# A change to a kernel

A Trainium2 kernel in raw Bass. Each change is traced through the code before it is run; then its result is given, and at the end why.

## The inputs

From the reference program:

~~~python
D_MODEL = 1024
BATCH = 1
SEQ = 512
DEPTH = 2
GRID_W = 64
MIX_WIDTH = 2 * D_MODEL
FOURIER_WIDTH = MIX_WIDTH // 2
N_FOURIER_GROUPS = 4
FOURIER_GROUP = FOURIER_WIDTH // N_FOURIER_GROUPS
ATTN_WIDTH = MIX_WIDTH - FOURIER_WIDTH
HEAD_DIM = 128
N_Q_HEADS = ATTN_WIDTH // HEAD_DIM
N_KV_HEADS = 2
Q_PER_KV = N_Q_HEADS // N_KV_HEADS
KV_WIDTH = N_KV_HEADS * HEAD_DIM
Q_BLOCK = 128
ROPE_THETA = 10000.0
ROPE_AXIS_DIM = HEAD_DIM // 2
RNN_WIDTH = MIX_WIDTH
N_RNN_BLOCKS = 16
RNN_BLOCK = RNN_WIDTH // N_RNN_BLOCKS
CONV_WIDTH = 4
CONV_LEFT = 2
RG_LRU_C = 8.0
NORM_EPS = 1e-6
EVEN_IN_WIDTH = 2 * FOURIER_WIDTH + ATTN_WIDTH + 2 * KV_WIDTH + ATTN_WIDTH
EVEN_SPLITS = (FOURIER_WIDTH,
               2 * FOURIER_WIDTH,
               2 * FOURIER_WIDTH + ATTN_WIDTH,
               2 * FOURIER_WIDTH + ATTN_WIDTH + KV_WIDTH,
               2 * FOURIER_WIDTH + ATTN_WIDTH + 2 * KV_WIDTH)
DEPTH_2 = 1
CHUNK = 64
EPS = 1e-6
GDN_HEADS = 8
GDN_DK = 128
def setup_inputs(seed=0):
    out = dict(first_inputs(seed))
    for name, value in second_inputs(seed + 1).items():
        if name != "x":
            out[name + "_2"] = value
    return out
def setup_inputs(seed=0):
    import zlib
    import numpy as np
    out = dict(_drawn_inputs(seed))
    spreads = {}
    factors = {'q_gain': 8.0,
     'k_gain': 4.675,
     'gate_a_b': 8.0,
     'gate_x_b': 5.785,
     'gdn_out_norm_w_2': 3.96,
     'hgrn_out_norm_w_2': 2.722,
     'norm_xattn_w_2': 5.196,
     'norm_mem_w_2': 5.15,
     'router_group_b_2': 64.0,
     'router_expert_b_2': 30.743,
     'final_norm_w_2': 7.628,
     'norm_ffn_w_2': 8.0}
    for name, (base, spread) in spreads.items():
        noise = np.random.default_rng([zlib.crc32(name.encode()), seed]).standard_normal(out[name].shape)
        drawn = base * np.exp(spread * noise) if base else spread * noise
        out[name] = jnp.asarray(drawn.astype(out[name].dtype))
    for name, factor in factors.items():
        out[name] = (out[name] * factor).astype(out[name].dtype)
    return out
~~~

## The kernel

This version passes the check below. Parts that the changes do not touch are left out, as marked.

~~~python
from contextlib import ExitStack
import numpy as np
import concourse.bass as bass
from concourse import mybir
F32 = mybir.dt.float32
F32R = mybir.dt.float32r
I32 = mybir.dt.int32
U32 = mybir.dt.uint32
ACT = mybir.ActivationFunctionType
ALU = mybir.AluOpType
AX = mybir.AxisListType
P = 128
SEQ = 512
# ... lines 14 to 24 left out
HEADS = 8
QC = 64
HF = P // 2
# ... lines 28 to 68 left out
    same = lambda w: i // w == j // w
# ... lines 70 to 87 left out
def build(nc, io):
# ... lines 89 to 181 left out
    def after(name, n):
        return sem(name), (REUSED[name][1] + n if name in REUSED else n)
    def sem(name):
        if name in REUSED:
            name = REUSED[name][0]
        if name not in sems:
            sems[name] = ctx.enter_context(nc.semaphore(name))
        return sems[name]
# ... lines 190 to 207 left out
    ident, m_le, m_gt, m_addT, m_addS = (masks[:, k] for k in range(5))
# ... lines 209 to 242 left out
    def panel(srcs, evac, nj=4):
# ... lines 244 to 280 left out
    pn = {}
# ... lines 282 to 324 left out
    HC, HS = GROUP // 2, SEQ // 2
# ... lines 326 to 338 left out
    XC = 6
# ... lines 340 to 348 left out
    qkvT = view("qkvT", 3, [P, 3 * HEADS, SEQ])
# ... lines 350 to 358 left out
    gs = [[view(f"gs{e}_{k}", r, [P, 2, P], at=at + 1024 * k) for k in range(8)] for e, (r, at) in enumerate(g_at)]
# ... lines 360 to 365 left out
    u_tok = view("u_tok", 6, [P, NT, HEADS, P])
# ... lines 367 to 409 left out
    both = scratch("both", [P, NT, NE])
    before = scratch("before", [P, NT + 1, NE])
# ... lines 412 to 454 left out
    CONV_W, GATE_AB, GATE_XB, CONV2 = PAR1, PAR1 + 64, PAR1 + 96, PAR2
    SS, RS, DECAY, HALF, LBC, OML, ST, SUMS = 0, 4, 8, 40, 72, 80, 96, 136
# ... lines 457 to 461 left out
    def pcol(c, n=1):
        return par[:, c:c + n]
    def f32(ap):
        return ap.bitcast(F32)
    class Chain:
        def __init__(self, eng, name):
            self.eng, self.sem, self.n = eng, sem(name), 0
        def __call__(self, ins):
            self.n += 1
            ins.then_inc(self.sem, 1)
        def wait(self):
            self.eng.wait_ge(self.sem, self.n)
        def link(self, ins):
            self(ins)
            self.wait()
# ... lines 477 to 488 left out
    apart = {panels[pn["qkv2"][0]]["units"][0]: (view("w_hi_apart", 4, [P, 4, 512], F32R), view("w_lo_apart", 4, [P, 4, 512], F32R, at=8192))}
    def split_to(m):
        return apart[m] if m in apart else (w_hi[m % SPL], w_lo[m % SPL])
    def tall_bank(p, j):
        return psum[4 + 2 * ((p - TALL) % 2) + j]
    def tall_end(p, j=1):
        return panels[p]["done"] + j + 1
# ... lines 496 to 507 left out
    def norm_bank(name, f):
        base = 4 * (pn[{"even": "f_in", "odd": "xr", "mix": "qkv2", "mem": "xk", "x": "xq"}[name]][0] % 2)
# ... lines 510 to 589 left out
    def _(pool):
# ... lines 591 to 621 left out
        for y in (y_dram, y_over):
            for half in range(2):
                load(y[SEQ * half:SEQ * half + SEQ].rearrange("(p r) (k n) -> p (r k) n", p=P, n=D // 4),
                     zeros[:].unsqueeze(1).to_broadcast([P, 4 * NT, D // 4]), "y_zero")
# ... lines 626 to 653 left out
        for f in range(2 * HEADS):
            if f % 2 == 0:
                pool.wait_ge(sem("silu2"), f // 2 + 1)
            if f == HEADS:
                pool.wait_ge(*after("l2_ss", 1))
            pool.tensor_tensor(sq[:, f % HEADS], qkvT[:, f], qkvT[:, f], ALU.mult).then_inc(sem("l2_sq"), 1)
        def part(e, dst, level):
            for r in HALVES:
                ins = pool.tensor_tensor(dst[r], gs[e][2][r, :, r], m_level[level][r].unsqueeze(1).to_broadcast([HF, 2, HF]), ALU.mult)
            return ins
        for n in range(0, 2 * HEADS, 4):
            for e in range(4):
                pool.wait_ge(sem("g_M"), 2 * (n + e) + 2)
# ... lines 667 to 672 stand in the diff
                pool.wait_ge(*after("g_zero", 4))
            for e in range(4):
                part(e, below[e][:, 0], 1).then_inc(sem("g_M32"), 1)
            for e in range(4):
                part(e, below[e][:, 1], 2).then_inc(sem("g_M64"), 1)
            pool.wait_ge(sem("g_M64"), n + 4)
            for e in range(4):
                h, half = (n + e) // 2, e % 2
                q = qkvT[:, h, 256 * half:256 * half + 256].rearrange("p (c j) -> p c j", j=P)
                pool.wait_ge(sem("g_qk"), n + e + 1)
                pool.wait_ge(sem("g_EB"), n + e + 1)
                pool.tensor_tensor(q, q, gs[e][0][:], ALU.mult).then_inc(sem("g_qdec"), 1)
            pool.wait_ge(sem("g_qdec"), n + 4)
            for e in range(4):
# ... lines 687 to 689 left out
                for r in HALVES:
                    pool.tensor_copy(gs[e][7][r, :, r], g_R[e][r]).then_inc(sem("g_Rd"), 1)
# ... lines 692 to 695 left out
        last = panels[pn["br_b"][-1]]
        pool.wait_ge(sem("panel_done"), last["done"] + last["nj"])
# ... lines 698 to 738 left out
    def _(pe):
        stage_n = [0]
        def stage(wait=True):
            stage_n[0] += 1
            if wait:
                together(pe, stage_n[0])
        def gemm_unit(p, ui, act_in, feature, ntok=SEQ, js=None):
# ... lines 746 to 748 left out
            if js is None:
                js = range(pan["nj"])
            if 0 in js:
                pe.wait_ge(sem("lo_done"), m + 1)
            wh, wl = split_to(m)
            for j in js:
# ... lines 755 to 767 left out
                if last_unit:
                    mm.then_inc(sem("panel_done"), 1)
            if not last_unit and pan["nj"] - 1 in js:
                mm.then_inc(sem("unit_used"), 1)
        def banks_free(p):
            if p >= 2:
                old = panels[p - 2]
                pe.wait_ge(sem("evac_act" if old["evac"] == "A" else "evac_dve"), old["at"] + old["nj"])
# ... lines 776 to 786 left out
        def norm(name, after_panels=None):
# ... lines 788 to 791 left out
            for half, p in enumerate(after_panels):
                pe.wait_ge(sem("evac_dve"), panels[p]["at"] + panels[p]["nj"])
# ... lines 794 to 812 left out
        stage(wait=False)
        pe.wait_ge(sem("dft_in"), 16 * 6)
        RE, IM = slice(0, HC + 1), slice(HC + 1, GROUP)
        def channels(g):
            if g == 0:
                done = panels[pn["f_in"][0]]
                pe.wait_ge(sem("evac_act"), done["at"] + done["nj"])
# ... lines 820 to 834 left out
        pe.wait_ge(sem("evac_act"), done["at"] + done["nj"])
# ... lines 836 to 854 left out
        stage(wait=False)
# ... lines 856 to 862 left out
        pe.wait_ge(sem("evac_act"), old["at"] + old["nj"])
# ... lines 864 to 869 left out
        stage(wait=False)
# ... lines 871 to 873 left out
        stage(wait=False)
        for t in range(NT):
            pe.wait_ge(sem("rope_done"), t + 1)
            for hg in range(3):
                i = 3 * t + hg
                if i in (0, 4):
                    done = panels[pn["a_gate"][i // 4]]
                    pe.wait_ge(sem("evac_act"), done["at"] + done["nj"])
# ... lines 882 to 887 left out
        stage(wait=False)
# ... lines 889 to 917 left out
        for i in range(n_i):
# ... lines 919 to 928 left out
            for j in {n_i - 3: (0, 1), n_i - 2: (2,), n_i - 1: (3,)}.get(i, ()):
                pe.wait_ge(sem("at_exp"), n_i - 3 + j)
                gemm_unit(pn["even_out"][0], 0, mix, False, js=(j,))
# ... lines 932 to 934 left out
        stage(wait=False)
# ... lines 936 to 938 left out
        stage(wait=False)
        norm("odd", pn["even_out"])
        stage(wait=False)
        def tall(p, act_in):
            old = panels[p - 2]
            pe.wait_ge(sem("evac_act" if old["evac"] == "A" else "evac_dve"), old["at"] + old["nj"])
# ... lines 945 to 947 left out
            for j in range(2):
                for k in range(KD):
# ... lines 950 to 952 left out
                    for x, (st, mv) in enumerate(((st_h, ah), (st_l, ah), (st_h, al))):
                        mm = pe.matmul(tall_bank(p, j)[:], st, mv, start=k == 0 and x == 0, stop=k == KD - 1 and x == 2)
                mm.then_inc(sem("panel_done"), 1)
        def gates(blk):
            src = panels[pn["xr"][blk // 2]]
            pe.wait_ge(sem("evac_dve"), src["at"] + blk % 2 + 1)
# ... lines 959 to 971 left out
        stage(wait=False)
        def rnn_unit(o, u, js=range(NT)):
            if u == 0:
                if o == 0:
                    last = panels[pn["r_gate"][-1]]
                    pe.wait_ge(sem("evac_act"), last["at"] + last["nj"])
# ... lines 978 to 984 left out
            for j in js:
# ... lines 986 to 991 left out
                if u == 3:
                    mm.then_inc(sem("panel_done"), 1)
# ... lines 994 to 1004 left out
        stage(wait=False)
        for j in (2, 3):
            pe.wait_ge(sem("evac_dve"), panels[pn["odd_out"][1]]["evac_at"][j])
# ... lines 1008 to 1036 left out
        def bank(e, b):
            return psum[2 * e + b]
        def two(e, b, at, f, inc=None):
            for c in range(2):
                mm = pe.matmul(bank(e, b)[:, at + c * P:at + c * P + P], *f(c), start=True, stop=True)
            if inc:
                mm.then_inc(sem(inc), 1)
        def blocks(e, b, at, f, inc=None):
            for c in range(2):
                for r in HALVES:
                    mm = pe.matmul(bank(e, b)[r, at + c * HF:at + c * HF + HF], *f(c, r), start=True, stop=True)
            if inc:
                mm.then_inc(sem(inc), 1)
        def two_T(e, b, at, f, inc=None):
            for c in range(2):
                mm = pe.transpose(bank(e, b)[:, at + c * P:at + c * P + P], f(c), ident)
# ... lines 1053 to 1056 left out
        def tile(n, f, e, c):
            t = 2 * (e % 2) + c
            return qkvT[:, f * HEADS + head(n, e), t * P:t * P + P]
# ... lines 1060 to 1062 left out
        def query_products(n, es):
            for e in es:
                if n:
                    pe.wait_ge(sem("g_uw"), 2 * (n - 4 + e) + 2)
                two(e, 1, 256, lambda c: (tile(n, 1, e, c), tile(n, 0, e, c)), "g_qk")
        def others(n, es):
            for e in es:
                pe.wait_ge(sem("g_M"), 2 * (n + e) + 2)
                blocks(e, 0, 0, lambda c, r: (gs[e][2][r, c, r], ident[r, r]), "g_NT")
        def squares_of(n, es):
            for e in es:
                pe.wait_ge(sem("g_N16"), n + e + 1)
                pe.wait_ge(sem("g_M16"), n + e + 1)
# ... lines 1076 to 1078 left out
        for n, p in enumerate(pn["qkv2"]):
            if n == 11:
                pe.wait_ge(*after("l2_mul", HEADS + 2))
                pe.wait_ge(sem("g_ready"), 1)
                grams(0, (0, 1))
                query_products(0, (0, 1))
# ... lines 1085 to 1087 left out
            if n == 3:
                decays_T()
            if n == 5:
                sums_of_decays()
                square_sums(0)
# ... lines 1093 to 1107 stand in the diff
        for n in range(0, 2 * HEADS, 4):
            if n:
                others(n, EE)
                squares_of(n, EE)
            for e in EE:
# ... lines 1113 to 1118 stand in the diff
                pe.wait_ge(sem("g_4"), n + e + 1)
                pe.wait_ge(sem("g_R2"), n + e + 1)
                blocks(e, 0, P, lambda c, r: (nm16[e][r, 0, c], nm16[e][r, 1, c]))
                blocks(e, 0, 0, lambda c, r: (nm16[e][r, 1, c], g_R[e][r, c]), "g_R4pe")
            for e in EE:
                pe.wait_ge(sem("g_8"), n + e + 1)
# ... lines 1125 to 1132 stand in the diff
                two_T(e, 1, 256, lambda c: tile(n, 2, e, c), "g_kvT")
            for lv in range(2):
                for e in EE:
                    pe.wait_ge(sem(("g_R8", "g_J0")[lv]), n + e + 1)
                    pe.wait_ge(sem(("g_M32", "g_M64")[lv]), n + e + 1)
# ... lines 1138 to 1144 left out
            for e in EE:
                pe.wait_ge(sem("g_J1"), n + e + 1)
                for c in range(2):
                    pe.matmul(bank(e, 0)[UP, c * HF:c * HF + HF], g_R[e][UP, c], ident[UP, UP], start=True, stop=True)
                    mm = pe.matmul(bank(e, 1)[UP, c * HF:c * HF + HF], gs[e][2][LOW, c, UP], g_R[e][LOW, c], start=True, stop=True)
                mm.then_inc(sem("g_TYpe2"), 1)
            for e in EE:
                pe.wait_ge(sem("g_TY2"), n + e + 1)
                pe.wait_ge(*after("g_Y2", n + e + 1))
                for c in range(2):
                    mm = pe.matmul(bank(e, 1)[UP, c * HF:c * HF + HF], nm2[e][UP, 0, c], nm2[e][UP, 1, c], start=True, stop=True)
# ... lines 1156 to 1158 left out
            for e in EE:
                pe.wait_ge(sem("g_J2"), n + e + 1)
                pe.wait_ge(*after("g_Rd", 2 * (n + e) + 2))
                two(e, 1, 0, lambda c: (gs[e][7][:, c], g_vB[e][:, c]))
                two(e, 1, 256, lambda c: (g_kS[e][:, c], gs[e][7][:, c]), "g_uwpe")
            if n + 4 < 2 * HEADS:
                query_products(n + 4, EE)
        stage()
        for t in range(NT):
            s_in = gstate[t % 2]
            ts = slice(t * P, t * P + P)
            if t:
                for h in range(HEADS):
                    if h % 4 == 0:
                        pe.wait_ge(*after("s_new", 2 * (t - 1) + h // 4 + 1))
                    mm = pe.matmul(psum[h // 4][:, (h % 4) * P:(h % 4) * P + P], qkvT[:, HEADS + h, ts], s_in[:, h],
# ... lines 1175 to 1177 left out
            for h in range(HEADS):
# ... lines 1179 to 1183 left out
                if t:
                    pe.matmul(out, qkvT[:, h, ts], s_in[:, h], start=True, stop=False)
# ... lines 1186 to 1188 left out
            if t < NT - 1:
                for h in range(HEADS):
                    mm = pe.matmul(psum[4 + h // 4][:, (h % 4) * P:(h % 4) * P + P], qkvT[:, 2 * HEADS + h, ts], vnew[:, h],
# ... lines 1192 to 1194 left out
        def branch(b, w_panels):
            o = u_tok[:].rearrange("p t h d -> p t (h d)") if b == "a" else hintra[:].rearrange("p t h d -> p t (h d)")
            gate = pn["gate_" + b]
            gemm(gate[0:1], hT, True)
            for half in range(2):
                last = panels[(pn["og_" + b] + gate)[1 + half]]
                pe.wait_ge(sem("evac_act"), last["at"] + last["nj"])
# ... lines 1202 to 1216 left out
        stage(wait=False)
# ... lines 1218 to 1220 left out
        last = panels[pn["i"][-1]]
        pe.wait_ge(sem("evac_act"), last["at"] + last["nj"])
# ... lines 1223 to 1234 left out
        stage(wait=False)
# ... lines 1236 to 1276 left out
        stage(wait=False)
# ... lines 1278 to 1281 left out
        stage(wait=False)
# ... lines 1283 to 1287 left out
        stage(wait=False)
        banks_free(pn["mix_out"][1])
        gemm_unit(pn["mix_out"][1], 0, merged_in, False)
        last = panels[pn["mix_out"][0]]
        pe.wait_ge(sem("evac_dve"), last["at"] + last["nj"])
# ... lines 1293 to 1304 left out
        for half in range(2):
            last = panels[pn["xv"][half]]
            pe.wait_ge(sem("evac_act"), last["at"] + last["nj"])
# ... lines 1308 to 1337 left out
        last = panels[pn["xq"][0]]
        pe.wait_ge(sem("evac_act"), last["at"] + last["nj"])
# ... lines 1340 to 1342 left out
        stage(wait=False)
        for i in range(n_x):
            if i + 3 < n_x:
                xscores(i + 3)
            if i == 0:
                last = panels[pn["xq"][1]]
                pe.wait_ge(sem("evac_act"), last["at"] + last["nj"])
# ... lines 1350 to 1357 left out
            for j in {n_x - 3: (0, 1), n_x - 2: (2,), n_x - 1: (3,)}.get(i, ()):
                pe.wait_ge(*after("xa_exp", n_x - 3 + j))
                gemm_unit(pn["xo"][0], 0, attended, False, js=(j,))
        xattend(XH - 1)
        stage(wait=False)
        gemm_unit(pn["xo"][0], 1, attended, False)
        gemm(pn["xo"][1:2], attended, False)
        stage(wait=False)
# ... lines 1366 to 1372 left out
        for half, p in enumerate(pn["xo"]):
            pe.wait_ge(sem("evac_dve"), panels[p]["at"] + panels[p]["nj"])
# ... lines 1375 to 1495 left out
    def _(act):
        stage_n = [0]
        next_hi = [0]
        def stage(wait=True):
            stage_n[0] += 1
            act.activation(mark_a[0:1, 0:1], mark_a[0:1, 1:2], ACT.Copy).then_inc(sem("act_stage"), 1)
            if wait:
                together(act, stage_n[0])
# ... lines 1504 to 1524 left out
        def read(p, x, evac):
            for j in range(panels[p]["nj"]):
                act.wait_ge(sem("panel_done"), panels[p]["done_at"][j])
                ins = evac(x, j, psum[4 * (p % 2) + j])
                if panels[p]["evac"] == "A":
                    ins.then_inc(sem("evac_act"), 1)
# ... lines 1531 to 1538 left out
        def norm_rows(name, src, tiles=range(NT), added=None):
            for t in tiles:
                if added:
                    act.wait_ge(sem("evac_dve"), panels[added]["evac_at"][t])
                square(name, src, t)
                root(name, t)
        def norm_T(name, g, hi, nt=NT):
            for f in range(KD):
                act.wait_ge(sem("norm_T"), feat_at[name] + (f | 1 if name == "mem" else f) + 1)
                bank = norm_bank(name, f)
                act.activation(hi[:, f], bank, ACT.Copy, scale=pcol(g + f)).then_inc(sem("norm_hi"), 1)
# ... lines 1550 to 1552 left out
        act.activation(pcol(G_EVEN, KD), psum[0][:, 0:KD], ACT.Copy).then_inc(sem("par_done"), 1)
# ... lines 1554 to 1560 left out
        stage(wait=False)
        for k, (r, n, c) in enumerate(((KD, 104 - KD, KD), (0, 128, PAR1), (0, 96, PAR2))):
            act.wait_ge(sem("par_T"), k + 2)
            act.activation(pcol(c, n), psum[5 + k][:, r:r + n], ACT.Copy).then_inc(sem("par_done"), 1)
# ... lines 1565 to 1571 left out
        stage(wait=False)
# ... lines 1573 to 1581 left out
        def qkv_out(x, j, bank):
            for h in range(4 if x < 2 else NKV):
                n = j * (NQ + NKV) + 4 * x + h
                act.activation(squares[n // 32][:, n % 32], bank[:, h * HD:h * HD + HD], ACT.Square, accum_out=col(ST + n))
            return act.activation(q_tok[:, j, x * 512:x * 512 + 512] if x < 2 else kv_tok[:, j], bank[:], ACT.Copy)
# ... lines 1587 to 1590 left out
        stage(wait=False)
# ... lines 1592 to 1598 left out
        stage(wait=False)
# ... lines 1600 to 1628 left out
        stage(wait=False)
        norm_rows("odd", resid, added=pn["even_out"][-1])
        norm_T("odd", G_ODD, hT_hi)
        stage(wait=False)
        def conv_base(i):
            for j in range(2):
# ... lines 1635 to 1637 left out
                act.wait_ge(sem("panel_done"), tall_end(pn["xr"][i], j))
                act.activation(xc[:, f % XC], tall_bank(pn["xr"][i], j)[:], ACT.Identity, scale=pcol(CONV_W + 2 * RB + f),
                               bias=pcol(CONV_B + f)).then_inc(sem("conv_base"), 1)
        def gate_silu(i):
            for j in range(2):
                act.wait_ge(sem("panel_done"), tall_end(pn["r_gate"][i], j))
                act.activation(rgate[:, 2 * i + j], tall_bank(pn["r_gate"][i], j)[:], ACT.Silu).then_inc(sem("evac_act"), 1)
        def sigmoids(blk):
            if blk >= BATCH:
                act.wait_ge(sem("rg_prod"), blk - BATCH + 1)
            for d in range(2):
                it = 2 * blk + d
                for g, dst in enumerate((rr, ri)):
                    act.wait_ge(sem("gate_done"), 2 * it + g + 1)
                    act.activation(dst[:, it % 8], psum[(2 * it + g) % 4][:], ACT.Sigmoid,
                                   bias=pcol((GATE_AB, GATE_XB)[g] + d * RB + blk)).then_inc(sem("gate_sig"), 1)
# ... lines 1654 to 1669 left out
        def rnn_hi(k):
            act.wait_ge(sem("panel_done"), tall_end(pn["r_gate"][-1]))
# ... lines 1672 to 1699 left out
        stage(wait=False)
# ... lines 1701 to 1719 left out
        stage(wait=False)
        for t in range(NT):
            act.wait_ge(sem("evac_dve"), panels[pn["odd_out"][-1]]["evac_at"][t])
# ... lines 1723 to 1729 left out
        def conv2_base(n):
            p = pn["qkv2"][n]
            if n == 0:
                act.wait_ge(*after("h_rows", NT))
            for j in range(2):
                f = 2 * n + j
                act.wait_ge(sem("panel_done"), tall_end(p, j))
                act.activation(qkvT[:, f], tall_bank(p, j)[:], ACT.Copy, scale=pcol(CONV2 + 72 + f)).then_inc(sem("conv2_base"), 1)
        def silu2(n):
            done = panels[pn["qkv2"][n]]
            act.wait_ge(sem("evac_dve"), done["at"] + done["nj"])
            pair = qkvT[:, 2 * n:2 * n + 2]
            act.activation(pair, pair, ACT.Silu).then_inc(sem("silu2"), 1)
# ... lines 1743 to 1749 left out
        def l2_fetch(a):
            act.wait_ge(*after("l2_saved", 32 * a + 32))
            if a:
                act.wait_ge(*after("l2_mul", HEADS))
# ... lines 1754 to 1756 left out
        def gbank(e, b, at=0, n=256):
            return psum[2 * e + b][:, at:at + n].rearrange("p (c j) -> p c j", j=P)
        def halves(e, b, at=0, n=P, r=slice(0, P)):
            w = psum[2 * e + b][r, at:at + n]
            return w.rearrange("p (x c j) -> p x c j", c=2, j=HF) if n == 2 * P else w.rearrange("p (c j) -> p c j", j=HF)
        def decay_rows(n, es):
            for e in es:
                if n:
                    act.wait_ge(sem("g_qdec"), n + e - 3)
                act.activation(gs[e][0][:], u_tok[:, 2 * (e % 2):2 * (e % 2) + 2, (n + e) // 2], ACT.Exp).then_inc(sem("g_EB"), 1)
        def decays(n, es, slot, name):
            for e in es:
                act.wait_ge(*after(name, n + e + 1))
                for c in range(2):
                    k = (2 * (e % 2) + c) * HEADS + (n + e) // 2
                    ins = act.activation(gs[e][slot][:, c], gs[e][slot][:, c], ACT.Exp, bias=col((GG if slot == 1 else CUM) + k),
                                         scale=1.0 if slot == 1 else -1.0)
                ins.then_inc(sem("g_decT" if slot == 1 else "g_dec"), 1)
        m = panels[pn["qkv2"][0]]["units"][0]
        hi_to(m + 2)
        for n in range(3 * HEADS // 2):
# ... lines 1778 to 1780 left out
            if n == 9:
                act.wait_ge(*after("l2_ss", 2))
                act.wait_ge(*after("cum_saved", 16))
                act.dma_start(u_tok[:].rearrange("p t h d -> p (t h) d"),
                              cum_dram.rearrange("(a n) d -> a n d", a=1).to_broadcast([P, NT * HEADS, P])).then_inc(sem("cum_back"), 16)
            if n < 11:
                hi_to(m + n + 3)
                silu2(n)
# ... lines 1789 to 1816 left out
            if n == 10:
                act.wait_ge(*after("cum_back", 16))
                act.activation(col(ELAST, 32).rearrange("p (t h) -> p t h", h=HEADS), u_tok[:, :, :, P - 1], ACT.Exp).then_inc(sem("g_ecum"), 1)
# ... lines 1820 to 1822 left out
        stage(wait=False)
# ... lines 1824 to 1826 left out
        for n in range(0, 2 * HEADS, 4):
# ... lines 1828 to 1830 left out
            if n == 0:
                decays(0, EE, 1, "g_DT")
            for e in EE:
                act.wait_ge(sem("g_4pe"), n + e + 1)
                act.wait_ge(sem("g_R1"), n + e + 1)
                act.activation(nm16[e][:], halves(e, 0, 0, 2 * P), ACT.Copy).then_inc(sem("g_4"), 1)
# ... lines 1837 to 1844 stand in the diff
                    act.wait_ge(sem(f"g_TYpe{lv}"), n + e + 1)
                    act.activation(nm2[e][:], halves(e, 0, 0, 2 * P), ACT.Copy).then_inc(sem(f"g_TY{lv}"), 1)
                if lv == 1 and n + 4 < 2 * HEADS:
                    decay_rows(n + 4, EE)
            for e in EE:
                act.wait_ge(sem("g_TYpe2"), n + e + 1)
                act.activation(nm2[e][UP, 0], halves(e, 0, 0, P, UP), ACT.Copy).then_inc(sem("g_TY2"), 1)
            for e in EE:
                act.wait_ge(sem("g_Jpe2"), n + e + 1)
                act.activation(gs[e][7][UP, :, LOW], halves(e, 1, 0, P, UP), ACT.Copy).then_inc(sem("g_J2"), 1)
            if n + 4 < 2 * HEADS:
                decays(n + 4, EE, 2, "g_D")
            for e in EE:
                act.wait_ge(sem("g_uwpe"), n + e + 1)
                h, half = (n + e) // 2, e % 2
                act.activation(u_tok[:, 2 * half:2 * half + 2, h], gbank(e, 1), ACT.Copy).then_inc(sem("g_uw"), 1)
                act.activation(qkvT[:, HEADS + h, 256 * half:256 * half + 256], psum[2 * e + 1][:, 256:512], ACT.Copy).then_inc(sem("g_uw"), 1)
            if n + 4 < 2 * HEADS:
                decays(n + 4, EE, 1, "g_DT")
        stage()
        for t in range(NT):
            for hg in range(2):
                act.wait_ge(*after("s_ope", 2 * t + hg + 1))
                act.activation(u_tok[:, t, 4 * hg:4 * hg + 4], psum[2 + hg][:].rearrange("p (h d) -> p h d", d=P),
                               ACT.Copy).then_inc(sem("s_o"), 1)
        def branch(b, w_panels):
# ... lines 1871 to 1883 left out
            if b == "b":
                last = panels[w_panels[0]]
                for k in range(2):
                    act.wait_ge(sem("evac_dve"), last["at"] + 4 * k + 4)
# ... lines 1888 to 1931 left out
        stage(wait=False)
        hi_to(next_hi[0] + 1)
        last = panels[pn["mix_out"][-1]]
        act.wait_ge(sem("evac_dve"), last["at"] + last["nj"])
        norm_rows("x", resid)
        gemm(pn["xk"], lambda x, j, bank: act.activation(xkT[:, 4 * x + j], bank[:, 0:MEM], ACT.Copy))
# ... lines 1938 to 1979 left out
        stage(wait=False)
# ... lines 1981 to 2078 left out
    def _(dve):
        own = Chain(dve, "dve_own")
        stage_n = [0]
        next_lo = [0]
        def stage(wait=True):
            stage_n[0] += 1
            dve.memset(mark_d[0:1, 0:1], 0.0).then_inc(sem("dve_stage"), 1)
            if wait:
                together(dve, stage_n[0])
        def lo_to(m_end):
            while next_lo[0] < min(m_end, len(split_of)):
                m = next_lo[0]
                dve.wait_ge(sem("hi_done"), m + 1)
                dve.tensor_tensor(split_to(m)[1][:], raw[split_of[m] % RAW][:], f32(split_to(m)[0][:]),
                                  ALU.subtract).then_inc(sem("lo_done"), 1)
                next_lo[0] += 1
        def gemm(ps, evac, ahead=SPL, before_last=None, read_last=True):
            for x, p in enumerate(ps):
                m0 = panels[p]["units"][0]
                lo_to(m0 + 2)
# ... lines 2099 to 2111 left out
        def read_one(p, x, j, evac):
            dve.wait_ge(sem("panel_done"), panels[p]["done_at"][j])
            evac(x, j, psum[4 * (p % 2) + j]).then_inc(sem("evac_dve"), 1)
# ... lines 2115 to 2122 left out
        def scale(name, src, t, rows=None, gain=None):
# ... lines 2124 to 2126 left out
            if gain is None:
                ins = dve.tensor_scalar(out[:, t], src[:, t], col(RS + t), None, ALU.mult)
            else:
                ins = dve.scalar_tensor_tensor(out[:, t], src[:, t], col(RS + t), gain[:], ALU.mult, ALU.mult)
            ins.then_inc(sem("norm_rows"), 1)
# ... lines 2132 to 2139 left out
        def norm_T(name, g, hi, lo, nt=NT):
            for f in range(KD):
                dve.wait_ge(sem("norm_hi"), feat_at[name] + (f | 1 if name == "mem" else f) + 1)
                bank = norm_bank(name, f)
                dve.scalar_tensor_tensor(lo[:, f], bank, pcol(g + f), f32(hi[:, f]), ALU.mult, ALU.subtract).then_inc(sem("norm_lo"), 1)
# ... lines 2145 to 2164 left out
        lo_to(1)
# ... lines 2166 to 2187 left out
        stage(wait=False)
# ... lines 2189 to 2193 left out
        lo_to(next_lo[0] + 1)
        for i in range(KD):
            dve.wait_ge(sem("y_odd"), i + 1)
            even, odd = psum[i][:, 1:HS], y_odd[:, i]
            s, back = slice(1, HS), slice(SEQ - 1, HS, -1)
            plus, minus = (s, back) if i % 2 == 0 else (back, s)
# ... lines 2200 to 2202 left out
        stage(wait=False)
        dve.wait_ge(sem("par_done"), 4)
        dve.scalar_tensor_tensor(col(T0, 32), pcol(LAM, 32), -1.0, pcol(LAM, 32), ALU.mult, ALU.max).then_inc(sem("lam_abs"), 1)
        dve.tensor_tensor(col(T2, 8), pcol(LB, 8), pcol(LB + 8, 8), ALU.subtract).then_inc(sem("lb_diff"), 1)
        dve.wait_ge(sem("lam_exp"), 1)
        own.link(dve.tensor_scalar(col(T0, 32), pcol(LAM, 32), -1.0, None, ALU.mult))
# ... lines 2209 to 2223 left out
        last = panels[pn["qkv"][-1]]
        dve.wait_ge(sem("evac_act"), last["at"] + last["nj"])
# ... lines 2226 to 2231 left out
        for t in range(NT):
            if t in (1, 2):
                lo_to(next_lo[0] + 1)
            for buf, h0, n, gi in parts:
                x = buf[:, t, 0:n * HD].rearrange("p (h d) -> p h d", d=HD)
                rs = col(ST + t * 10 + h0, n).unsqueeze(2).to_broadcast([P, n, HD])
# ... lines 2238 to 2250 left out
        stage(wait=False)
# ... lines 2252 to 2255 left out
        stage(wait=False)
# ... lines 2257 to 2269 left out
        for i in range(n_i):
# ... lines 2271 to 2279 left out
            if i in (10, 14):
                lo_to(next_lo[0] + 1)
# ... lines 2282 to 2287 left out
        stage(wait=False)
# ... lines 2289 to 2292 left out
        stage(wait=False)
        def conv(i):
            for j in range(2):
                f = 2 * i + j
                bank, x = tall_bank(pn["xr"][i], j), xc[:, f % XC]
                dve.wait_ge(sem("conv_base"), f + 1)
                dve.wait_ge(sem("panel_done"), tall_end(pn["xr"][i], j))
                def tap(n, dst, src):
                    return dve.scalar_tensor_tensor(x[:, dst], bank[:, src], pcol(CONV_W + n * RB + f), x[:, dst], ALU.mult, ALU.add)
                own.link(tap(0, slice(2, SEQ), slice(0, SEQ - 2)))
                own.link(tap(1, slice(1, SEQ), slice(0, SEQ - 1)))
                tap(3, slice(0, SEQ - 1), slice(1, SEQ)).then_inc(sem("evac_dve"), 1)
# ... lines 2305 to 2308 left out
        def recurrence(blk):
            dve.wait_ge(sem("rg_sqrt"), blk // 2 + 1)
            for it in (2 * blk, 2 * blk + 1):
# ... lines 2312 to 2316 left out
                back = slice(None, None, -1) if it % 2 else slice(None)
                own(dve.tensor_tensor_scan(h[:, back], a[:, back], u[:, back], 0.0, ALU.mult, ALU.add))
# ... lines 2319 to 2328 left out
        for s in range(4):
            m = first + 4 * s
            lo_to(m + 2)
# ... lines 2332 to 2336 left out
            lo_to(m + 3)
# ... lines 2338 to 2340 left out
            lo_to(m + 4)
# ... lines 2342 to 2344 left out
            lo_to(m + 5)
            if s:
                recurrence(4 * s - 2)
        stage(wait=False)
        rnn_lo(0)
        recurrence(11)
        lo_to(OUT0 + 2)
        rnn_lo(1)
        floors(6)
        lo_to(OUT0 + 3)
        rnn_lo(2)
        recurrence(12)
        lo_to(OUT0 + 4)
        recurrence(13)
        floors(7)
        lo_to(OUT0 + 5)
        recurrence(14)
        lo_to(OUT0 + 6)
        recurrence(15)
        lo_to(OUT0 + 7)
        rnn_lo(3)
        lo_to(OUT0 + 9)
        dve.wait_ge(sem("resid_back"), 16)
        stage(wait=False)
# ... lines 2369 to 2372 left out
        def with_gain(t):
            dve.wait_ge(sem("evac_dve"), panels[pn["odd_out"][1]]["evac_at"][t])
# ... lines 2375 to 2412 left out
        with_gain(3)
        scale_final(1)
        first_variance(3)
        both_variances(3)
        scale_mix(3)
# ... lines 2418 to 2435 stand in the diff
            dve.wait_ge(*after("late_in", 80))
            dve.wait_ge(sem("ab_act"), 2)
            ab = col(ABC, 64).rearrange("p (t x) -> p t x", x=2 * HEADS)
            own.link(dve.tensor_tensor(th(T0), ab[:, :, 0:HEADS], gdn_par[:, 1:2].to_broadcast([P, NT, HEADS]), ALU.add))
# ... lines 2440 to 2442 left out
            own.link(dve.scalar_tensor_tensor(th(GG), th(GG), -1.0, col(T3, 8).unsqueeze(1).to_broadcast([P, NT, HEADS]),
# ... lines 2444 to 2452 left out
        def l2_scale(a, hs):
            dve.wait_ge(*after("l2_back", 16 * a + 16))
            dve.wait_ge(sem("silu2"), (a + 1) * HEADS // 2)
            for h in hs:
                f = a * HEADS + h
                dve.wait_ge(*after("l2_sq", f + 1))
                dve.tensor_tensor(qkvT[:, f], qkvT[:, f], l2_all[:, h], ALU.mult).then_inc(sem("l2_mul"), 1)
        EE = range(4)
        def gbank(e, b, at=0):
            return psum[2 * e + b][:, at:at + 256].rearrange("p (c j) -> p c j", j=P)
        def mask2(m):
            return m.unsqueeze(1).to_broadcast([P, 2, P])
        def halves(e, b, at=0, r=slice(0, P)):
            return psum[2 * e + b][r, at:at + P].rearrange("p (c j) -> p c j", j=HF)
        def half2(m):
            return m.unsqueeze(1).to_broadcast([P, 2, HF])
# ... lines 2469 to 2472 left out
        def tokens_of(n, f, e):
            return qkvT[:, f * HEADS + head(n, e), 256 * (e % 2):256 * (e % 2) + 256].rearrange("p (c j) -> p c j", j=P)
        def differences(n, es, slot, mask, name):
            for e in es:
                if n:
                    dve.wait_ge(sem("g_TYpe2" if slot == 2 else "g_uwpe"), n + e - 3)
                dve.tensor_tensor(gs[e][slot][:], u_tok[:, 2 * (e % 2):2 * (e % 2) + 2, head(n, e)], mask2(mask), ALU.add).then_inc(sem(name), 1)
        def systems(n, es):
            for e in es:
                dve.wait_ge(sem("g_gram"), n + e + 1)
                dve.wait_ge(sem("g_dec"), n + e + 1)
                for c in range(2):
                    dve.scalar_tensor_tensor(gs[e][2][:, c], gbank(e, 0, 256)[:, c], col(NBETA + (2 * (e % 2) + c) * HEADS + head(n, e)),
                                             gs[e][2][:, c], ALU.mult, ALU.mult).then_inc(sem("g_M"), 1)
# ... lines 2487 to 2496 left out
        m = panels[pn["qkv2"][0]]["units"][0]
        lo_to(m + 2)
        for n in range(3 * HEADS // 2):
            if n == 11:
                l2_scale(1, range(4, HEADS))
# ... lines 2502 to 2508 stand in the diff
            if n == 1:
                dve.wait_ge(sem("ab_hi"), 1)
                dve.tensor_tensor(wab_lo[:], w_ab[:], f32(wab_hi[:]), ALU.subtract).then_inc(sem("ab_lo"), 1)
            if n == 3:
# ... lines 2513 to 2523 left out
                l2_scale(0, range(0, 4))
            if n == 8:
                l2_variance(1)
                l2_scale(0, range(4, HEADS))
# ... lines 2528 to 2546 stand in the diff
                    dve.tensor_tensor(g_R[e][:], halves(e, b), g_R[e][:], ALU.add).then_inc(sem(name), 1)
            for e in EE:
                dve.wait_ge(sem("g_R2pe"), n + e + 1)
                dve.tensor_tensor(g_R[e][:], halves(e, 1), g_R[e][:], ALU.add).then_inc(sem("g_R2"), 1)
                dve.wait_ge(sem("g_qk"), n + e + 1)
                dve.wait_ge(*after("g_decT", n + e + 1))
                dve.tensor_tensor(intraT[:, head(n, e), 2 * (e % 2):2 * (e % 2) + 2], gbank(e, 1, 256), gs[e][1][:],
# ... lines 2554 to 2561 stand in the diff
            for e in EE:
                dve.wait_ge(sem("g_TYpe2"), n + e + 1)
# ... lines 2564 to 2569 stand in the diff
        for t in range(NT):
            s_in, s_out = gstate[t % 2], gstate[(t + 1) % 2]
            for hg in range(2):
                hs = slice(4 * hg, 4 * hg + 4)
                if t:
                    dve.wait_ge(*after("s_ws", 2 * (t - 1) + hg + 1))
                    dve.wait_ge(*after("s_ds", 2 * (t - 1) + hg + 1))
                    dve.tensor_tensor(vnew[:, hs], u_tok[:, t, hs], psum[hg][:].rearrange("p (h d) -> p h d", d=P),
                                      ALU.subtract).then_inc(sem("s_v"), 1)
                else:
                    dve.tensor_copy(vnew[:, hs], u_tok[:, t, hs]).then_inc(sem("s_v"), 1)
            if t < NT - 1:
                if t:
                    dve.wait_ge(*after("g_ecum", 3))
                    own(dve.tensor_tensor(s_out[:], s_in[:], th(ELAST)[:, t].unsqueeze(2).to_broadcast([P, HEADS, P]), ALU.mult))
# ... lines 2585 to 2593 left out
        def branch(b, w_panels):
            o = u_tok if b == "a" else hintra
# ... lines 2596 to 2601 left out
            w = out_norm[:, 0 if b == "a" else 1].unsqueeze(1).to_broadcast([P, HEADS, HD])
            for t in range(NT):
                own(dve.tensor_tensor(o[:, t], o[:, t], col(ST + HEADS * t, HEADS).unsqueeze(2).to_broadcast([P, HEADS, HD]), ALU.mult))
            own.wait()
            lo_to(next_lo[0] + 1)
# ... lines 2607 to 2611 left out
            dve.wait_ge(sem("evac_act"), last["at"] + last["nj"])
# ... lines 2613 to 2616 left out
            for f in range(KD):
                if f == 4:
                    lo_to(next_lo[0] + 1)
# ... lines 2620 to 2622 left out
            if b == "a":
                gemm(w_panels, lambda x, j, bank: dve.tensor_tensor(merged[:, 4 * x + j], bank[:], merged[:, 4 * x + j], ALU.mult))
            else:
                def evac(x, j, bank):
                    f = 4 * x + j
                    own.link(dve.tensor_tensor(gate_b[:, f], bank[:], gate_b[:, f], ALU.mult))
# ... lines 2629 to 2635 left out
                lo_to(next_lo[0] + 1)
# ... lines 2637 to 2640 left out
        def scale_keys(hs):
# ... lines 2642 to 2644 left out
            for h in hs:
# ... lines 2646 to 2651 left out
                dve.tensor_tensor(cum, col(T0 + 8 * h, 8).unsqueeze(2).to_broadcast([P, SEQ // QC, QC]), cum, ALU.subtract).then_inc(sem("h_d"), 1)
# ... lines 2653 to 2656 left out
        last = panels[pn["f"][-1]]
        dve.wait_ge(sem("evac_act"), last["at"] + last["nj"])
        for h in H8:
            dve.tensor_scalar(forget[:, h], forget[:, h], col(OML + h), col(LBC + h), ALU.mult, ALU.add).then_inc(sem("h_f"), 1)
        for h in H8:
# ... lines 2662 to 2664 left out
            if h == 5:
                lo_to(next_lo[0] + 1)
        gemm(pn["q"], None)
        own.wait()
        last = panels[pn["q"][-1]]
        dve.wait_ge(sem("evac_act"), last["at"] + last["nj"])
        scale_keys(H8[0:4])
        lo_to(next_lo[0] + 2)
# ... lines 2673 to 2675 left out
        for h in H8:
            dve.wait_ge(*after("h_in", h + 1))
            dve.tensor_tensor(hwithin[:, :, h], psum[h][:, 0:NT * HF].rearrange("p (t j) -> p t j", j=HF),
                              m_hgrn[:, 0:HF].unsqueeze(1).to_broadcast([P, NT, HF]), ALU.mult).then_inc(sem("h_mask"), 1)
# ... lines 2680 to 2703 left out
        stage(wait=False)
        lo_to(next_lo[0] + 1)
# ... lines 2706 to 2710 left out
        stage(wait=False)
# ... lines 2712 to 2723 left out
        for i in range(n_x):
# ... lines 2725 to 2733 left out
            if i in (6, 10):
                lo_to(next_lo[0] + 1)
# ... lines 2736 to 2743 left out
        stage(wait=False)
# ... lines 2745 to 2760 left out
        own.link(dve.tensor_tensor(logits[:], psum[4 * (pn["xo"][0] % 2)][:, 0:NT * R].rearrange("p (t n) -> p t n", n=R),
                                   b_router[:].unsqueeze(1).to_broadcast([P, NT, R]), ALU.add))
        def bc(ap, n):
            return ap.unsqueeze(2).to_broadcast([P, NT, n])
        def first_max(hot, vals, n, top):
# ... lines 2766 to 2768 left out
            own.link(dve.tensor_tensor(eq, eq, iota_neg[:, 0:n].unsqueeze(1).to_broadcast([P, NT, n]), ALU.mult))
            own.link(dve.tensor_reduce(idx, eq, AX.X, ALU.min))
            own.link(dve.tensor_tensor(hot, iota_neg[:, 0:n].unsqueeze(1).to_broadcast([P, NT, n]), bc(idx, n), ALU.is_equal))
# ... lines 2772 to 2774 left out
        groups = hot_g[:].unsqueeze(3).to_broadcast(full)
# ... lines 2776 to 2785 left out
        for a in range(2):
            own(dve.tensor_tensor(by_group(experts[:, a]), groups, hot_e[:, a].unsqueeze(2).to_broadcast(full), ALU.mult))
# ... lines 2788 to 2798 left out
        own.link(dve.tensor_tensor(picks, taken, iota[:, 0:NE].unsqueeze(1).to_broadcast([P, 2 * NT, NE]), ALU.mult))
# ... lines 2800 to 2808 left out
        def crossed(out, ap, n, which):
            tmp = over_e[:, 0:n * (NRB - 1)].rearrange("p (n k) -> p n k", k=NRB - 1)
            wide = [P, n, NRB - 1]
            own.link(dve.tensor_tensor(tmp, ap.unsqueeze(2).to_broadcast(wide), steps[:, which:which + 1].to_broadcast(wide), ALU.is_gt))
# ... lines 2813 to 2815 left out
        own.link(dve.tensor_tensor(pick[:], experts[:].rearrange("p a t e -> p a (t e)"), ranks.unsqueeze(1).to_broadcast([P, 2, NT * NE]), ALU.mult))
# ... lines 2817 to 2820 left out
        own.link(dve.tensor_tensor(picks, taken, start[:].unsqueeze(1).to_broadcast([P, 2 * NT, NE]), ALU.mult))
# ... lines 2822 to 2832 left out
        dve.tensor_tensor(hot_b[:], hot_b[:], slot_id[:].unsqueeze(2).to_broadcast(wide), ALU.mult).then_inc(sem("rt_taken"), 1)
# ... lines 2834 to 2900 left out
        with dve.If(n_over > 0):
# ... lines 2902 to 2908 left out
            for t in range(NT):
                for a in range(2):
                    ins = weighted(t, a)
                    ins.then_inc(sem("over_added"), 1)
# ... lines 2913 to 2940 left out
~~~

## The check

Each version is built for the chip and then run in the instruction-level simulator with its race detector on. The run must end, and the outputs must be finite and agree with the reference within bounds. A version can fail by a data race, a semaphore race, a deadlock, NaN or inf, wrong values, a read of memory that it has not written, or a refusal by the build. The simulator fills memory that was never written with NaN and refuses most reads of bytes that still belong to an earlier tile.

## Change 1, to the kernel above

~~~diff
--- before.py
+++ after.py
@@ -667,6 +667,14 @@
                 if n:
                     pool.wait_ge(sem("g_uwpe"), n + e - 3)
                 part(e, nm16[e][:, 1], 0).then_inc(sem("g_M16"), 1)
+                if n == 0 and e == 1:
+                    pool.wait_ge(sem("g_M16"), 2)
+                    pool.wait_ge(*after("cum_back", 16))
+                    pool.wait_ge(sem("panel_done"), tall_end(pn["qkv2"][11]))
+                    for i in range(4):
+                        pool.tensor_tensor(gs[i][1][:], u_tok[:, 2 * (i % 2):2 * (i % 2) + 2, i // 2],
+                                           m_addT.unsqueeze(1).to_broadcast([P, 2, P]), ALU.add).then_inc(sem("g_DT"), 1)
+                    pool.wait_ge(*after("g_DT", 4))
             if n == 0:
                 for e in range(4):
                     pool.memset(gs[e][7][LOW, :, UP], 0.0).then_inc(sem("g_zero"), 1)
@@ -1093,15 +1101,14 @@
             if n == 8:
                 square_sums(1)
         stage(wait=False)
+        others(0, (0, 1))
         last = panels[pn["qkv2"][-2]]
         pe.wait_ge(sem("evac_dve"), last["at"] + last["nj"])
         grams(0, (2,))
         query_products(0, (2,))
-        others(0, (0, 1))
         last = panels[pn["qkv2"][-1]]
-        pe.wait_ge(sem("evac_dve"), last["at"] + last["nj"])
+        pe.wait_ge(sem("evac_dve"), last["at"] + 1)
         grams(0, (3,))
-        query_products(0, (3,))
         squares_of(0, (0, 1))
         others(0, (2, 3))
         squares_of(0, (2, 3))
@@ -1113,6 +1120,9 @@
                 pe.wait_ge(sem("g_2"), n + e + 1)
                 blocks(e, 0, 0, lambda c, r: (nm2[e][r, 1, c], nm2[e][r, 0, c]))
                 blocks(e, 0, P, lambda c, r: (nm2[e][r, 0, c], nm2[e][r, 1, c]), "g_4pe")
+                if n == 0 and e == 3:
+                    pe.wait_ge(sem("evac_dve"), last["at"] + last["nj"])
+                    query_products(0, (3,))
                 pe.wait_ge(sem("g_R1"), n + e + 1)
                 blocks(e, 1, 0, lambda c, r: (nm2[e][r, 1, c], g_R[e][r, c]), "g_R2pe")
             for e in EE:
@@ -1125,8 +1135,10 @@
                 pe.wait_ge(sem("g_R4"), n + e + 1)
                 blocks(e, 1, 0, lambda c, r: (nm2[e][r, 0, c], g_R[e][r, c]), "g_R8pe")
             if n == 0:
+                pe.wait_ge(sem("silu2"), 3 * HEADS // 2 - 1)
+                pe.wait_ge(*after("l2_mul", 2 * HEADS))
+            if n == 12:
                 pe.wait_ge(sem("silu2"), 3 * HEADS // 2)
-                pe.wait_ge(*after("l2_mul", 2 * HEADS))
             for e in EE:
                 pe.wait_ge(sem("g_R8"), n + e + 1)
                 two_T(e, 1, 0, lambda c: tile(n, 1, e, c))
@@ -1837,8 +1849,9 @@
             for e in EE:
                 act.wait_ge(sem("g_R4"), n + e + 1)
                 act.activation(nm2[e][:, 0], halves(e, 0, P), ACT.Copy).then_inc(sem("g_8"), 1)
-            if n == 0:
+            if n == 4:
                 silu2(11)
+            if n == 8:
                 hi_to(m + 14)
             for lv in range(2):
                 for e in EE:
@@ -2418,18 +2431,23 @@
         norm_T("mix", G_MIX, hT_hi, hT_lo)
         for t in (2, 3):
             scale_final(t)
-        def conv2(n):
-            p = pn["qkv2"][n]
-            for j in range(2):
-                f, bank = 2 * n + j, tall_bank(p, j)
+        def tap2(n, j, back):
+            p, f = pn["qkv2"][n], 2 * n + j
+            if back == 1:
                 dve.wait_ge(sem("conv2_base"), f + 1)
                 dve.wait_ge(sem("panel_done"), tall_end(p, j))
+            else:
+                own.wait()
+            ins = dve.scalar_tensor_tensor(qkvT[:, f, back:SEQ], tall_bank(p, j)[:, 0:SEQ - back], pcol(CONV2 + (3 - back) * 24 + f),
+                                           qkvT[:, f, back:SEQ], ALU.mult, ALU.add)
+            if back < 3:
+                own(ins)
+            else:
+                ins.then_inc(sem("evac_dve"), 1)
+        def conv2(n, js=range(2)):
+            for j in js:
                 for back in (1, 2, 3):
-                    ins = dve.scalar_tensor_tensor(qkvT[:, f, back:SEQ], bank[:, 0:SEQ - back], pcol(CONV2 + (3 - back) * 24 + f),
-                                                   qkvT[:, f, back:SEQ], ALU.mult, ALU.add)
-                    if back < 3:
-                        own.link(ins)
-                ins.then_inc(sem("evac_dve"), 1)
+                    tap2(n, j, back)
         def th(c):
             return col(c, 32).rearrange("p (t h) -> p t h", h=HEADS)
         def decays():
@@ -2502,7 +2520,8 @@
                 dve.wait_ge(*after("cum_back", 16))
                 differences(0, (0, 1), 2, m_addS, "g_D")
                 systems(0, (0, 1))
-                differences(0, (0, 1), 1, m_addT, "g_DT")
+                conv2(n, (0,))
+                break
             conv2(n)
             if n < 11:
                 lo_to(min(m + n + 3, m + 13))
@@ -2528,19 +2547,23 @@
                 l2_inverse(1)
             if n == 9:
                 l2_scale(1, range(0, 4))
-        stage(wait=False)
         near(0, (0, 1))
         dve.wait_ge(sem("hT_saved"), 16)
+        dve.wait_ge(sem("panel_done"), tall_end(pn["qkv2"][11]))
         differences(0, (2, 3), 2, m_addS, "g_D")
+        tap2(11, 1, 1)
         systems(0, (2, 3))
+        tap2(11, 1, 2)
         near(0, (2, 3))
-        differences(0, (2, 3), 1, m_addT, "g_DT")
         for n in range(0, 2 * HEADS, 4):
             if n:
                 near(n, EE)
             for e in EE:
                 dve.wait_ge(sem("g_N16"), n + e + 1)
                 dve.tensor_tensor(g_R[e][:], nm16[e][:, 0], half2(ident_half), ALU.add).then_inc(sem("g_R1"), 1)
+            if n == 0:
+                tap2(11, 1, 3)
+                stage(wait=False)
             def grow(pe_sem, b, name):
                 for e in EE:
                     dve.wait_ge(sem(pe_sem), n + e + 1)
@@ -2554,8 +2577,6 @@
                                   ALU.mult).then_inc(sem("g_intra"), 1)
             grow("g_R4pe", 0, "g_R4")
             grow("g_R8pe", 1, "g_R8")
-            if n == 0:
-                lo_to(m + 14)
             keys_values(n, EE)
             grow("g_Jpe0", 1, "g_J0")
             grow("g_Jpe1", 1, "g_J1")
@@ -2564,6 +2585,8 @@
                 dve.tensor_copy(nm2[e][UP, 1], halves(e, 1, r=UP)).then_inc(sem("g_Y2"), 1)
             if n + 4 < 2 * HEADS:
                 differences(n + 4, EE, 2, m_addS, "g_D")
+                if n == 8:
+                    lo_to(m + 14)
                 systems(n + 4, EE)
                 differences(n + 4, EE, 1, m_addT, "g_DT")
         stage()
~~~

### Trace

1. Hunks in the diff's order.
 - Pool: after `part(1, ...)` at n = 0 it adds three waits, four adds into `gs[0..3][1]` from `u_tok` and `m_addT` (increments on `g_DT`), and a wait for `g_DT` 4.
 - PE, before the loop: `others(0, (0, 1))` moves up, `grams(0, (3,))` waits for `at + 1` only, and `query_products(0, (3,))` leaves.
 - PE loop: `query_products(0, (3,))` returns at n = 0, e = 3 behind the full `evac_dve` count (psum[7]).
 - PE: the `silu2` wait is 11 at n = 0 and 12 at n = 12. The `l2_mul` wait stays at n = 0.
 - ACT: `silu2(11)` moves to n = 4 and `hi_to(m + 14)` to n = 8.
 - DVE: `tap2` replaces the inner part of `conv2`. Panel 11 does j = 0 and breaks, both `g_DT` blocks for n = 0 go, and the three taps of f = 23 are interleaved. `stage(wait=False)` and `lo_to(m + 14)` move later.

2. Split taps. For f = 23, `tap2(11, 1, 1)` waits for `conv2_base` 24 and for the panel, and counts on `own`. Backs 2 and 3 begin with `own.wait()`, which covers the preceding tap. Each tap reads and writes the same `qkvT[:, 23]` row, so the wait matters, and it is present each time. For j = 0 the order is back 1, wait, back 2, wait, back 3, then `evac_dve`, as before. Increments are one per j, so the totals of `evac_dve` agree. This closes.

3. Does PE touch psum[6] or psum[7] too early? `tall_bank` gives panel 11 one pair of banks from 4..7. The old waits put e = 2 (banks 4, 5) behind panel 10 and e = 3 (banks 6, 7) behind panel 11. `grams(0, (3,))` now waits for `last["at"] + 1`, which is tap 3 of f = 22 and frees psum[6]. `systems` reads the gram from `gbank(e, 0, 256)`, so it sits in bank 6. `others` writes `blocks(e, 0, 0, ...)`, also bank 6. `query_products` writes psum[7] at 256 and now stands behind `last["at"] + last["nj"]`, with `blocks(e, 1, 0, ...)` after it. The body of `squares_of` is left out. Its place between `g_N16` and `g_2`, next to the block pair in bank 0 for `g_4pe`, suggests bank 0, but its bank is not printed.

4. Can the late tap deadlock? PE at e = 3 needs `tap2(11, 1, 3)`, which DVE issues after `g_R1` for e = 0..3. Those need `g_N16` 4, hence `near(0, (2, 3))`, hence `g_NT` 4 from `others(0, (2, 3))`, which PE issued before its loop. `g_2` for e = 0..3 comes from ACT. ACT's `decays(0, EE, 1, "g_DT")` needs `g_DT` 4 from Pool. Pool needs `g_M` 4, `cum_back` and `panel_done` for panel 11, none of which depends on the PE loop. DVE gives `g_intra` its `g_qk` 4 after PE's e = 3 block, and `tap2(..., 3)` precedes that wait. No cycle appears.

5. `others(0, (0, 1))` before the wait for panel 10: it needs `g_M` 4, from `systems(0, (0, 1))`, which follows `conv2(10)` and `g_gram` 2 issued at PE's n == 11. It writes psum[0] and psum[2], whose grams `systems` has already read by `g_M` 4. This closes.

6. Values. At n = 0, 4, 8 the heads are 0..5, so `tile(n, 2, e, c)` reads f = 16..21. `silu2` 11 covers pairs 0..10, that is f up to 21. At n = 12, f = 22 and 23 are read behind `silu2` 12, issued by ACT at n = 4 after the full `evac_dve` count. `lo_to(m + 14)` at n = 8 waits for `hi_done`, which ACT gives before its `lv` loop of n = 8. DVE reaches it after `g_TYpe2` work, which lies later. No cycle there. DMA waits tied to `dve_stage` or `lo_done` are left out.

7. `g_DT` changes owner. Pool makes counts 1..4 and waits for 4. DVE makes count 5 in `differences(4, EE, 1, ...)` behind `g_uwpe` 1, which PE gives only after `g_Rd` from Pool, later in Pool's program. The two writers are ordered, and ACT's waits 1..4 can be met only by Pool. For slots `gs[0][1]` and `gs[1][1]`, `g_M` 4 carries what DVE had seen before `systems`, and `cum_back` covers the read of `u_tok`. The inputs are SBUF tensors, legal for GpSimd.

8. Slots `gs[2][1]` and `gs[3][1]`: who used these bytes last? Each `gs{e}` is eight 1024-byte views from one region offset. The old DVE code wrote nothing to `gs[2]` or `gs[3]` before `dve.wait_ge(sem("hT_saved"), 16)`. Its first write after it was `differences(0, (2, 3), 2, ...)`. The new DVE code adds `dve.wait_ge(sem("panel_done"), tall_end(pn["qkv2"][11]))` there, since the conv of j = 1 no longer supplies that wait. Both waits together describe views laid over `hT`: the last reading panel must finish, and so must the DMA that saves `hT`.

9. Does Pool have both? Its block waits for `g_M` 4 (loop), `g_M16` 2, `cum_back` 16 and `panel_done` of panel 11. `g_M` 4 comes from `systems(0, (0, 1))` inside DVE's n == 11 trip, before `near(0, (0, 1))` and before the `hT_saved` wait. `cum_back` is another DMA, issued by ACT behind `cum_saved`. In the printed lines `panel_done` shows that PE finished reading, not that the save did. The Trainium skill's DMA page says that only the full completion count shows that a DMA is done, and that nothing orders DMAs across the engines. So in the printed lines none of the four waits carries the save's completion.

10. Was the old Pool covered? Its first writes around e = 2, 3 (`part(2, ...)`, the memset of `gs[e][7]`) stood behind `g_M` 6 and 8, from `systems(0, (2, 3))`, after DVE's `hT_saved` wait. The new block at e == 1 runs ahead of that chain. The old `g_DT` writes for (2, 3) were DVE's own, after the same wait. The edge between the save's read and the write of `gs[2][1]` and `gs[3][1]` is therefore gone in the printed lines. An earlier Pool wait on `hT_saved` could stand in the omitted lines 626 to 653, and the region table is omitted too.

11. Weighing. The counts, banks and cycles close, apart from the unseen bank in `squares_of`. The strongest fault is Pool's add into `gs[2][1]` and `gs[3][1]` with no order against the DMA that saves `hT`. In time the save probably ends long before panel 11, so values would likely be right, and the detector would be what reports it. The forecast is a data race, with room for an unseen wait.

Verdict before the run: it fails with a data race (chance of passing: 42 in 100).

### Result

The version passed the check. It also gave the right result on a Trainium2 chip.

## Why change 1 passed

A near version failed with a data race:

~~~text
RaceCondition: Serialization hazard (Pool instruction with Q7 core 0 reading SBUF partitions 64-79 then Pool instruction with Q7 core 4 reading SBUF partitions 64-79): the earlier instruction is Pool instruction #124 and engine Pool is only synchronized with Pool instructions through #120 when the current instruction issues; two Q7 cores both reading, or both writing, the same 16 SBUF partitions at the same time can corrupt data and hang the Pool engine (seen on trn2 hardware). Make the Pool engine wait for the earlier instruction's completion before it issues the current one.
Earlier instruction:
[cut]
~~~

From that version to this one:

~~~diff
--- before.py
+++ after.py
@@ -669,4 +669,5 @@
                 part(e, nm16[e][:, 1], 0).then_inc(sem("g_M16"), 1)
                 if n == 0 and e == 1:
+                    pool.wait_ge(sem("g_M16"), 2)
                     pool.wait_ge(*after("cum_back", 16))
                     pool.wait_ge(sem("panel_done"), tall_end(pn["qkv2"][11]))
@@ -674,4 +675,5 @@
                         pool.tensor_tensor(gs[i][1][:], u_tok[:, 2 * (i % 2):2 * (i % 2) + 2, i // 2],
                                            m_addT.unsqueeze(1).to_broadcast([P, 2, P]), ALU.add).then_inc(sem("g_DT"), 1)
+                    pool.wait_ge(*after("g_DT", 4))
             if n == 0:
                 for e in range(4):
~~~

The easiest place to break is Pool's new block. `part` issues one `tensor_tensor` per half, so its second one starts at partition 64. The Q7 cores are counted from the operand's start partition, so core 0 then works on 64-79. The new adds into `gs[i][1]` start at partition 0 over all 128, so core 4 works on 64-79. The Trainium skill's GPSIMD page says consecutive Pool instructions are no barrier between cores. The message adds the rule that decides the case: two cores both reading, or both writing, the same 16 partitions need a wait between them.

Here `pool.wait_ge(sem("g_M16"), 2)` waits for both `part` results, e = 0 and e = 1, before the first add. The near version lacked it and failed with core 0 then core 4 on 64-79. That pair is likely the second half of `part(1, nm16[1][:, 1], 0)` and the first add. The message gives only #124 for the earlier one.

`pool.wait_ge(*after("g_DT", 4))` guards the reverse order: the adds, then `part(2, ...)`, whose start-64 half puts core 0 on partitions that core 4 used. A version without only that line was not run. The adds among themselves all start at partition 0, so each core keeps its own partitions.

The trace in hindsight. No step asked which Q7 core serves which partitions. Step 7 called the adds "legal for GpSimd", and step 9 listed `g_M16` 2 merely as one of four waits, without asking why Pool waits on its own semaphore. `for r in HALVES` beside a full `[P, 2, P]` add showed the change of start partition in print.

Steps 8 to 10 went wrong by treating a missing printed edge as a race. The detector reported no race, so the race that the trace named is not in this version as simulated; which edge or layout settles it is not printed. Step 11 ranked that guess as the strongest fault. The counts rechecked in steps 4, 6, 7 and 10 hold.

To carry over. When an instruction is added to the Pool queue among others whose operands start at another partition, map the Q7 cores from each start partition and look for a wait on Pool's own completions both before and after it.
